# A change to a kernel

A Trainium2 kernel in raw Bass. Each change is traced through the code before it is run; then its result is given, and at the end why.

## The inputs

From the reference program:

~~~python
D_MODEL = 1024
BATCH = 1
SEQ = 512
DEPTH = 2
HEAD_DIM = 64
FOX_HEADS = 6
DIFF_HEADS = 4
DIFF_QK_DIM = 32
DIFF_V_DIM = 64
DSA_HEADS = 6
DSA_KV_DIM = 64
IDX_HEADS = 4
IDX_DIM = 64
DSA_TOPK = 256
ROPE_THETA = 500000.0
ROPE_FRACTION = 4
Q_BLOCK = 128
NORM_EPS = 1e-6
FFN_HIDDEN = -(-8 * D_MODEL // (3 * 256)) * 256
MIX_WIDTH = FOX_HEADS * HEAD_DIM + DIFF_HEADS * DIFF_V_DIM + DSA_HEADS * HEAD_DIM
SPLIT_SIZES = (
    FOX_HEADS * HEAD_DIM,
    FOX_HEADS * HEAD_DIM,
    FOX_HEADS * HEAD_DIM,
    FOX_HEADS,
    DIFF_HEADS * 2 * DIFF_QK_DIM,
    DIFF_HEADS * 2 * DIFF_QK_DIM,
    DIFF_HEADS * DIFF_V_DIM,
    DSA_HEADS * HEAD_DIM,
    DSA_KV_DIM,
    DSA_KV_DIM,
    IDX_HEADS * IDX_DIM,
    IDX_DIM,
    IDX_HEADS,
)
IN_WIDTH = sum(SPLIT_SIZES)
GRID_W = 64
CTX_LEN = 256
ROPE_THETA_2 = 10000.0
A_HEADS = 8
A_KV_HEADS = 2
A_WINDOW = 128
A_BLOCK = 128
B_HEADS = 8
B_Q_LORA = 384
B_KV_LORA = 256
B_NOPE = 64
B_ROPE = 32
B_V = 64
B_BLOCK = 128
def setup_inputs(seed=0):
    out = dict(first_inputs(seed))
    for name, value in second_inputs(seed + 1).items():
        if name != "x":
            out[name + "_2"] = value
    return out
def setup_inputs(seed=0):
    import zlib
    import numpy as np
    out = dict(_drawn_inputs(seed))
    spreads = {}
    factors = {'attn_norm': 4.018,
     'fox_qn': 8.0,
     'fox_kn': 8.0,
     'diff_qn': 8.0,
     'diff_kn': 8.0,
     'diff_lk1': 4.837,
     'diff_lq2': 2.741,
     'diff_subln': 8.0,
     'dsa_qn': 8.0,
     'dsa_kn': 8.0,
     'ffn_norm': 4.813,
     'ctx_2': 3.185,
     'ada_b_2': 8.0,
     'norm_g_2': 8.0,
     'a_sink_2': 8.0,
     'b_q_norm_g_2': 8.0,
     'b_w_uq_2': 5.306,
     'b_kv_norm_g_2': 8.0,
     'c_rpb_2': 8.0}
    for name, (base, spread) in spreads.items():
        noise = np.random.default_rng([zlib.crc32(name.encode()), seed]).standard_normal(out[name].shape)
        drawn = base * np.exp(spread * noise) if base else spread * noise
        out[name] = __import__('jax').numpy.asarray(drawn.astype(out[name].dtype))
    for name, factor in factors.items():
        out[name] = (out[name] * factor).astype(out[name].dtype)
    return out
~~~

## The kernel

This version passes the check below. Parts that the changes do not touch are left out, as marked.

~~~python
from contextlib import ExitStack
import numpy as np
import concourse.bass as bass
from concourse import mybir
F32 = mybir.dt.float32
F32R = mybir.dt.float32r
ALU = mybir.AluOpType
ACT = mybir.ActivationFunctionType
AX = mybir.AxisListType
ds = bass.ds
P = 128
DM = 1024
KD = DM // P
S = 512
# ... lines 15 to 22 left out
NA = NT + NC
# ... lines 24 to 59 left out
def shape_tables():
# ... lines 61 to 71 left out
    col = np.arange(64)
# ... lines 73 to 96 left out
class Base(dict):
    def add(self, counts, times=1):
# ... lines 99 to 105 left out
class Chain:
    def __init__(self, sem):
        self.sem, self.n = sem, 1
    def step(self, ins):
        self.n = self.n + 1
        return ins.then_inc(self.sem, 1)
    def wait(self, e):
        if self.n != 1:
            e.wait_ge(self.sem, self.n)
def build_program(nc, I, consts, out):
    ctx = ExitStack()
    with ctx:
# ... lines 118 to 130 left out
        sink = fixed("sink", [P, 8])
# ... lines 132 to 151 left out
        R = X0 + KD * S * 4
# ... lines 153 to 232 left out
        bias2 = [at(f"bias2_{i}", [P, 2, 16, 64], F32, (R, R2 + 16384)[i]) for i in range(2)]
# ... lines 234 to 263 left out
        TAIL = B1 + 68352
        z_unit = at("z_unit", [P, S], F32, TAIL)
        inv_stage2 = at("inv_stage2", [P, NT, P], F32, TAIL + 2048)
        neg_max2, sums2, sums_inv2, sink_part, max2 = (at(n, [P, 96], F32, TAIL + 4096 + 384 * i) for i, n in enumerate(
            ("neg_max2", "sums2", "sums_inv2", "sink_part", "max2")))
        seed2 = sink_part
        vecs = at("vecs", [127, P], F32, R + 19000 - 19000 % 32)
        pad_rows = at("pad_rows", [CH, 16, 128], F32, PJ_END + 24576)
        ps = ctx.enter_context(nc.psum_tensor("ps", [P, 8, 512], F32))
        flat = ps[:].rearrange("p b c -> p (b c)")
# ... lines 274 to 283 left out
        sig = Signals()
        sig.x_loaded = semaphore("x_loaded")
        sig.x_half0 = semaphore("x_half0")
        sig.x_half1 = semaphore("x_half1")
        sig.consts = semaphore("consts")
        sig.pad_done = semaphore("pad_done")
        sig.pad_store = semaphore("pad_store")
        sig.out_stored = semaphore("out_stored")
        sig.out_scaled = semaphore("out_scaled")
        sig.w_high_done = semaphore("w_high_done")
        sig.w_low_done = semaphore("w_low_done")
        sig.w_used = semaphore("w_used")
        sig.bank_done = semaphore("bank_done")
        sig.evac_act = semaphore("evac_act")
        sig.evac_vec = semaphore("evac_vec")
        sig.sq_ready = semaphore("sq_ready")
        sig.sq_added = semaphore("sq_added")
        sig.ctx_copied = semaphore("ctx_copied")
        sig.gate_scaled = semaphore("gate_scaled")
        sig.silu_scaled = semaphore("silu_scaled")
        sig.sum_step = semaphore("sum_step")
        sig.root_ready = semaphore("root_ready")
        sig.inv_ready = semaphore("inv_ready")
        sig.full_ready = semaphore("full_ready")
        sig.part_high = semaphore("part_high")
        sig.part_low = semaphore("part_low")
        sig.ctx_part = semaphore("ctx_part")
        sig.staged_ready = semaphore("staged_ready")
        sig.qk_bank = semaphore("qk_bank")
        sig.qk_ready = semaphore("qk_ready")
        sig.scores_ready = semaphore("scores_ready")
        sig.max_ready = semaphore("max_ready")
        sig.probs_ready = semaphore("probs_ready")
        sig.probs_turned = semaphore("probs_turned")
        sig.turned_ready = semaphore("turned_ready")
        sig.turned_second = semaphore("turned_second")
        sig.sum_inverse = semaphore("sum_inverse")
        sig.o_ready = semaphore("o_ready")
        sig.o_done = semaphore("o_done")
        sig.eps_ready = semaphore("eps_ready")
        sig.parts_squared = semaphore("parts_squared")
        sig.parts_summed = semaphore("parts_summed")
        sig.parts_rooted = semaphore("parts_rooted")
        sig.parts_ready = semaphore("parts_ready")
        sig.gate_signed = semaphore("gate_signed")
        sig.gate_logs = semaphore("gate_logs")
        sig.gate_ready = semaphore("gate_ready")
        sig.gates_summed = semaphore("gates_summed")
        sig.gate_copied = semaphore("gate_copied")
        sig.gate_low = semaphore("gate_low")
        sig.idx_rotated = semaphore("idx_rotated")
        sig.z_store0 = semaphore("z_store0")
        sig.z_store1 = semaphore("z_store1")
        sig.z_load0 = semaphore("z_load0")
        sig.silu_ready = semaphore("silu_ready")
        sig.prod_ready = semaphore("prod_ready")
        sig.bias_load0 = semaphore("bias_load0")
        sig.bias_load1 = semaphore("bias_load1")
        sig.bias_masked = semaphore("bias_masked")
        sig.pool_prep = semaphore("pool_prep")
        sig.mod_ready = semaphore("mod_ready")
        sig.side_landed = semaphore("side_landed")
        sig.ada_landed0 = semaphore("ada_landed0")
        sig.ada_landed1 = semaphore("ada_landed1")
        sig.ada_half = semaphore("ada_half")
        sig.ada_added = semaphore("ada_added")
        sig.ada_done = semaphore("ada_done")
        sig.ada_taken = semaphore("ada_taken")
        sig.cond_ready = semaphore("cond_ready")
        sig.x_turned = semaphore("x_turned")
        sig.w_gated = semaphore("w_gated")
        sig.gate_stored = semaphore("gate_stored")
        sig.gate_landed = semaphore("gate_landed")
        sig.x_copied = semaphore("x_copied")
        sig.idx_staged = semaphore("idx_staged")
        sig.idx_turned = semaphore("idx_turned")
        sig.idx_copied = semaphore("idx_copied")
        sig.idx_scores = semaphore("idx_scores")
        sig.idx_relu = semaphore("idx_relu")
        sig.idx_used = semaphore("idx_used")
        sig.combined = semaphore("combined")
        sig.inverse_wide = semaphore("inverse_wide")
        sig.qk_high = semaphore("qk_high")
        sig.wide_ready = semaphore("wide_ready")
        sig.o_scaled = semaphore("o_scaled")
        sig.fold_ready = semaphore("fold_ready")
        sig.fold_taken = semaphore("fold_taken")
        sig.pair_squared = semaphore("pair_squared")
        sig.pair_summed = semaphore("pair_summed")
        sig.pair_rooted = semaphore("pair_rooted")
        sig.pair_inverse = semaphore("pair_inverse")
        sig.pair_wide = semaphore("pair_wide")
        sig.pair_done = semaphore("pair_done")
        sig.keep_ready = semaphore("keep_ready")
        sig.half_scored = semaphore("half_scored")
        sig.sink_ready = semaphore("sink_ready")
        sig.sink_exp = semaphore("sink_exp")
        sig.rope_staged = semaphore("rope_staged")
        sig.keys_staged = semaphore("keys_staged")
        sig.pair_staged = semaphore("pair_staged")
# ... lines 384 to 386 left out
            ctx.enter_context(nc.semaphore(n)) for n in ("vec_steps", "act_steps", "pool_steps", "pe_steps", "sp_steps"))
        stands_alone = ctx.enter_context(nc.semaphore("stands_alone"))
        def alone(e):
            e.sem_inc(stands_alone, 1)
# ... lines 391 to 441 left out
        class Product(Stage):
# ... lines 443 to 473 left out
            def spots(self, i, nk):
                tiles = list(self.order())
# ... lines 476 to 557 left out
        class Modulation:
# ... lines 559 to 566 left out
            def multiply(self, e, B, g, half, ch):
# ... lines 568 to 570 left out
                for k in range(4 * half, 4 * half + 4):
                    ch.wait(e)
                    for v in range(2):
                        acc, w, c = ada_acc[:, 2 * (g % 2) + v, :], ada_w[:, k, :], cond[:, k, v:v + 1]
                        if k == 0:
                            ins = e.tensor_scalar(acc, w, c, None, ALU.mult)
                        else:
                            ins = e.scalar_tensor_tensor(out=acc, in0=w, scalar=c, in1=acc, op0=ALU.mult, op1=ALU.add)
# ... lines 579 to 584 left out
            def total(self, e, B, g):
                e.wait_ge(sig.ada_added, B["ada_added"] + g + 1)
                e.wait_ge(sig.ada_taken, B["ada_taken"] + g)
                for m in range(self.SHARE):
                    for v in range(2):
                        mm = e.matmul(ps[:, 7, 2 * m + v:2 * m + v + 1], ada_acc[:, 2 * (g % 2) + v, m * P:(m + 1) * P], ones[:, 0:1],
                                      start=True, stop=True)
                mm.then_inc(sig.ada_done, 1)
# ... lines 593 to 608 left out
        class InProduct(Product):
# ... lines 610 to 696 left out
            scored = [(3, 0, 1), (3, 0, 2), (3, 1, 1), (4, 0, 0), (4, 0, 2), (4, 1, 0)]
# ... lines 698 to 772 left out
            def prepare(self, e, B, L, ch):
# ... lines 774 to 782 left out
                ch.wait(e)
# ... lines 784 to 786 left out
            def gate_signs(self, e, B, ch):
                zf, az, lg, mn = self.gate_fields()
                self.evacuated(e, B, 1)
                ch.wait(e)
                ch.step(e.tensor_tensor(zf, proj[:, :, FF:FF + FH], bc(self.row("fox_fb").unsqueeze(1), [P, NT, FH]), ALU.add))
                ch.wait(e)
                ch.step(e.tensor_scalar(mn, zf, 0.0, None, ALU.min))
                e.scalar_tensor_tensor(out=az, in0=zf, scalar=-1.0, in1=zf, op0=ALU.mult, op1=ALU.max).then_inc(sig.gate_signed, 1)
            def gate_sums(self, e, B, L, ch):
# ... lines 796 to 798 left out
                ch.wait(e)
# ... lines 800 to 802 left out
                ch.wait(e)
# ... lines 804 to 816 left out
            def stage_index(self, e, B, ch):
                for c, heads in ((IQ, IH), (IK, 1)):
                    ins = self.turn(e, ch, proj[:, :, c:c + heads * 64].rearrange("p t (h w) -> p t h w", h=heads), heads, 64)
                    if c == IQ:
                        ins.then_inc(sig.idx_rotated, 1)
# ... lines 822 to 824 left out
                ch.wait(e)
                e.tensor_copy(idx_keys[:].rearrange("p t (c w) -> p t c w", c=2),
                              bc(proj[:, :, IK:IK + 64].unsqueeze(2), [P, NT, 2, 64])).then_inc(sig.idx_staged, 1)
            def sum_squares(self, e, B, p):
# ... lines 829 to 831 left out
                e.reduce_sum(x.table(0), s4, AX.X).then_inc(sig.parts_summed, 1)
            def scale(self, e, B, ch, p):
# ... lines 834 to 836 left out
                ch.wait(e)
                v = x.view()
                ch.step(e.tensor_tensor(v, v, bc(x.table(280).unsqueeze(3), [P, NT, x.heads, x.width]), ALU.mult))
                ch.wait(e)
                for n, (name, c, heads) in enumerate(x.gains):
                    y = x.view(c, heads)
                    ins = e.tensor_tensor(y, y, bc(self.row(name).unsqueeze(1).unsqueeze(1), [P, NT, heads, x.width]), ALU.mult)
                    if x.turn or n < len(x.gains) - 1:
                        ch.step(ins)
                if x.turn:
                    ins = self.turn(e, ch, v, x.heads, x.width)
                ins.then_inc(sig.parts_ready, 1)
            def weigh_index(self, e, B, ch, n):
                t, c = self.rounds[n]
                w, sc = (t + 1) * P, score_tile(t)
                for half in range(2):
                    m, h = 2 * n + half, 2 * c + half
                    e.wait_ge(sig.idx_relu, B["idx_relu"] + m + 1)
                    if m == 0:
                        ch.wait(e)
                    else:
                        e.wait_ge(sig.idx_used, B["idx_used"] + m)
                    add = cst("causal")[:, 512 - w:512] if h == 0 else sc
                    e.scalar_tensor_tensor(out=sc, in0=relu_s[:, m % 4, 0:w], scalar=proj[:, t, IW + h:IW + h + 1],
                                           in1=add, op0=ALU.mult, op1=ALU.add).then_inc(sig.idx_used, 1)
# ... lines 862 to 953 left out
        class AddOut(Evac):
# ... lines 955 to 960 left out
            def vector(self, e, B, L, st, i, ch):
                follow, last = Base(B), self.follow and i == st.groups - 1
                follow.add(st.counts)
                for n, m, t0, nt in st.order():
# ... lines 965 to 967 left out
                    if self.gate is None:
                        e.tensor_tensor(x, ps[:, bank, 0:nt], x, ALU.add).then_inc(sig.evac_vec, 1)
                    else:
                        g = mod[:, self.gate, 16 + k, (0 if t0 == 0 else 1):(1 if t0 == 0 else 2)]
                        e.scalar_tensor_tensor(out=x, in0=ps[:, bank, 0:nt], scalar=g, in1=x, op0=ALU.mult, op1=ALU.add).then_inc(sig.evac_vec, 1)
# ... lines 973 to 997 left out
        class LatentOut(Evac):
            GROUP = (0, 0, 0, 1, 1)
# ... lines 1000 to 1012 left out
            def scalar(self, e, B, L, st, i, ch):
                e.wait_ge(sig.combined, B["combined"])
                for n, m, t0, nt in st.order():
# ... lines 1016 to 1019 left out
                    ins = e.activation(self.squared(c)[:, t0:t0 + nt], src, ACT.Square)
                    if t0:
                        ins.then_inc(sig.sq_ready, 1)
                    e.activation(lat_hi[:, c, t0:t0 + nt], src, ACT.Copy, scale=self.gain(c)).then_inc(sig.part_high, 1)
            def vector(self, e, B, L, st, i, ch):
                ch.wait(e)
# ... lines 1026 to 1030 left out
            def gpsimd(self, e, B, L, st, i, ch):
                n = 0
                for m in range(st.tiles):
                    c = self.k0 + m
                    if self.added(c):
# ... lines 1036 to 1039 left out
                        total = lat_sum[:, self.GROUP[c], :]
                        e.tensor_tensor(total, total, self.squared(c), ALU.add).then_inc(sig.sq_added, 1)
# ... lines 1042 to 1055 left out
        class QueriesUp(Product):
# ... lines 1057 to 1070 left out
            def scalar(self, e, B, L, ch):
                for b, i, odd in self.each(B):
                    self.cuts(e, b, i, odd, cut_high)
                    if i == 0:
                        bank = self.bank(0, 6)
                        e.wait_ge(sig.sum_step, B["sum_step"] + 1)
                        for g, size in enumerate((QL, KVL)):
                            ins = e.activation(lat_inv[:, g, :], ps[:, bank, g * NA:g * NA + NA], ACT.Sqrt, scale=1.0 / size, bias=eps_col[:, 0:1])
                        ins.then_inc(sig.root_ready, 1)
# ... lines 1080 to 1089 left out
        class KeysIn(Product):
# ... lines 1091 to 1093 left out
            def sync(self, e, B, L, ch):
                w = I["ab_in_w_2"][0]
                for j in range(2):
                    e.wait_ge(sig.w_low_done, B["piece"] + j + 1)
                    dst = w_raw[j][:, 0:4 * 288].rearrange("p (k c) -> p k c", k=4)
                    e.dma_start(dst[:, :, 256:288], by_k(w, 4 * j, 4, slice(KR, KR + 32))).then_inc(sig.side_landed, 16)
                    e.wait_ge(sig.side_landed, B["side_landed"] + 16 * (j + 1))
                    e.dma_start(dst[:, :, 0:256], by_k(w, 4 * j, 4, slice(KA, KA + 256))).then_inc(landed[j], 16)
# ... lines 1102 to 1265 left out
        class Gained(Stage):
# ... lines 1267 to 1295 left out
            def gpsimd(self, e, B, L, ch):
                for k in range(1, KD):
# ... lines 1298 to 1300 left out
                    e.tensor_tensor(square_sum[:], square_sum[:], self.squares_[:, k % 2, :], ALU.add).then_inc(sig.sq_added, 1)
# ... lines 1302 to 1312 left out
            def root(self, e, B, dst, src):
                e.wait_ge(sig.sum_step, B["sum_step"] + 1)
                e.activation(dst, src, ACT.Sqrt, scale=1.0 / DM, bias=eps_col[:, 0:1]).then_inc(sig.root_ready, 1)
# ... lines 1316 to 1357 left out
        class WideUnit:
            def __init__(self, kind, group, head, chunk, t0, tiles, q, k, value, q_low=None, k_low=None):
                self.q_low, self.k_low = q_low, k_low
                self.kind, self.group, self.head, self.chunk, self.t0, self.tiles = kind, group, head, chunk, t0, tiles
                self.q, self.k, self.value = q, k, value
                self.cols = len(tiles) * P
        class WidePairs(Stage):
            ORDER = (("H0", 0), ("T1", 0), ("T1", 1), ("H0", 1), ("T1", 2), ("H1", 0), ("H0", 2), ("H1", 1), ("T0", 0), ("H1", 2), ("T0", 1), ("T0", 2))
            def __init__(self, units, turns, first_turn, prologue, o_all, vector_banks, grid=False, lows=()):
                self.units, self.turns, self.first_turn, self.prologue = units, turns, first_turn, prologue
                self.o_all, self.vector_banks, self.grid, self.lows = o_all, vector_banks, grid, lows
                self.probs, self.probs_t = (probs3, probs_t3) if grid else (probs2, probs_t2)
                self.steps = []
                for u, x in enumerate(units):
                    if x.tiles[0][2]:
                        self.steps += [(u, (j,)) for j in range(len(x.tiles))]
                    else:
                        self.steps.append((u, tuple(range(len(x.tiles)))))
                self.col = [0]
                for _, js in self.steps:
                    self.col.append(self.col[-1] + 2 * len(js))
                self.first, self.final = {}, {}
                for s, (u, _) in enumerate(self.steps):
                    self.first.setdefault(u, s)
                    self.final[u] = s
                self.ends = {s: u for u, s in self.final.items()}
                N, U = len(self.steps), len(units)
                self.N, self.U = N, U
                self.mid = {}
                for i, (it, *_) in enumerate(turns):
                    if i >= prologue:
                        self.mid.setdefault(it, []).append(i)
                self.paired = [self.local(s) and units[self.steps[s][0]].kind != "mla" for s in range(N)]
                self.rest = [self.total(s) > 512 * self.banks_of(s) for s in range(N)]
                self.sinks = sum(x.kind == "window" for x in units)
                self.spare, prior = {}, None
                for s in range(-1, N):
                    for event in [("turn", i) for i in self.mid.get(s, [])] + ([("wide", self.ends[s])] if s in self.ends else []):
                        self.spare[event] = prior
# ... lines 1397 to 1410 stand in the diff
                return self.units[self.steps[s][0]]
            def tile(self, s):
                u, js = self.steps[s]
                return self.units[u].tiles[js[0]]
            def local(self, s):
                return self.tile(s)[2] * P
            def keys(self, s):
                return self.local(s) + CTX
            def total(self, s):
                return (self.col[s + 1] - self.col[s]) * self.keys(s)
            def banks_of(self, s):
                return self.vector_banks[self.unit(s).kind]
            def base(self, s):
                return 1536 * (s % 2)
            def start(self, s):
                return self.base(s) + (512 - self.local(s) if self.local(s) else 0)
            def row(self, s, r):
                n = self.keys(s)
                return flat[:, self.start(s) + r * n:self.start(s) + (r + 1) * n]
# ... lines 1430 to 1433 left out
            def firsts(self, s):
                return min(512 * self.banks_of(s), self.total(s))
            def seconds(self, s):
                return sum(self.rest[:s])
# ... lines 1438 to 1441 left out
            def tensor(self, e, B, L, ch):
                def turn(i, bank):
# ... lines 1444 to 1448 left out
                    mm.then_inc(sig.qk_bank, 1)
                def scores(s):
                    u, js = self.steps[s]
                    x = self.units[u]
                    block, lo, nl, mask = self.tile(s)
                    n, w = self.keys(s), nl * P
                    if js[0] == 0:
                        e.wait_ge(sig.qk_ready, B["qk_ready"] + self.first_turn[x.group])
                    if s == 1:
                        e.wait_ge(sig.qk_ready, B["qk_ready"] + self.prologue)
# ... lines 1459 to 1477 left out
                    else:
                        for where, n in self.ORDER:
                            m = int(where[1])
                            if where == "T0" and n == 0:
                                e.wait_ge(sig.half_scored, B["half_scored"] + sum(map(bool, self.paired[:s + 1])))
# ... lines 1483 to 1486 left out
                            if where == "T1" and n == 2:
                                mm.then_inc(sig.half_scored, 1)
# ... lines 1489 to 1491 left out
                    mm.then_inc(sig.scores_ready, 1)
# ... lines 1493 to 1503 left out
                def values(s):
                    u, js = self.steps[s]
# ... lines 1506 to 1510 left out
                    for c, j in enumerate(js):
                        for i in range(nb):
                            for m in range(2):
                                b = (m * len(js) + c) * nb + i
# ... lines 1515 to 1517 left out
                def wide(u):
                    self.spare_bank(e, B, ("wide", u))
                    e.wait_ge(sig.staged_ready, B["staged_ready"] + u + 1)
                    for t in range(len(self.units[u].tiles)):
# ... lines 1522 to 1525 left out
                if not self.grid:
                    keep_warm(e, 6, 4)
                for s in range(-1, self.N + 1):
                    if s == 1:
                        keep_warm(e, 6, 3)
                    if s + 1 < self.N:
                        scores(s + 1)
                    if s == 0:
                        keep_warm(e, 6, 10 if self.grid else 5)
                    if 0 <= s < self.N:
# ... lines 1536 to 1544 left out
                    if s in self.ends:
                        wide(self.ends[s])
            def scalar(self, e, B, L, ch):
                def copy_turned(i, bank):
                    _, g, dst, _, rows_, n, _, kind = self.turns[i]
                    e.wait_ge(sig.qk_bank, B["qk_bank"] + i + 1)
                    if i >= self.prologue and g >= 2:
                        last = max(s for s in range(self.N) if self.unit(s).group == g - 2)
                        e.wait_ge(sig.scores_ready, B["scores_ready"] + last + 1)
                    src = ps[0:rows_, bank, 0:n * P]
                    if kind == "two":
                        src = src.rearrange("p (m b c) -> p m b c", m=2, c=P)
                    else:
                        src = src.rearrange("p (b c) -> p b c", c=P)
# ... lines 1559 to 1571 stand in the diff
                                               bias=neg_max2[:, c:c + 1], accum_out=sums2[:, c:c + 1])
                            if t < tiles - 1:
                                ch.step(ins)
                        ins.then_inc(sig.probs_ready, 1)
                def copy_probs(s):
                    a, b = 512 * self.banks_of(s), self.total(s)
                    e.wait_ge(sig.probs_turned, B["probs_turned"] + 2 * s + 2)
                    if s >= 2:
                        e.wait_ge(sig.o_ready, B["o_ready"] + s - 1)
                    e.activation(self.probs_t[s % 2][:, a:b], flat[:, self.base(s) + a:self.base(s) + b], ACT.Copy).then_inc(sig.turned_second, 1)
                def copy_o(u):
                    x = self.units[u]
                    e.wait_ge(sig.o_ready, B["o_ready"] + self.final[u] + 1)
                    if u:
                        e.wait_ge(sig.o_scaled, B["o_scaled"] + u)
                    e.activation(o_raw2[:, 0:x.cols], ps[:, 6, 0:x.cols], ACT.Copy).then_inc(sig.o_done, 1)
                def sink_exp(u):
                    a, b = self.col[self.first[u]], self.col[self.final[u] + 1]
# ... lines 1590 to 1599 left out
                def load_bias(p):
                    for m in range(2):
                        for half in range(2):
                            e.dma_start(bias2[p % 2][64 * half:64 * half + 64, m, 1:15, :],
# ... lines 1604 to 1609 left out
                if self.grid:
                    load_bias(1)
                for s in range(-1, self.N + 1):
                    if 0 <= s < self.N and self.rest[s]:
                        copy_probs(s)
                    for i in self.mid.get(s, [])[:1]:
                        copy_turned(i, 7)
                    if s + 1 < self.N:
                        exps(s + 1)
                    for i in self.mid.get(s, [])[1:]:
                        copy_turned(i, 7)
                    if s in self.cut_at:
                        p, c = self.cut_at[s]
                        if p >= 2:
                            e.wait_ge(sig.scores_ready, B["scores_ready"] + 4 * (p - 2) + 4)
                        pair_high(e, p, c)
                    if s - 1 in self.ends:
                        copy_o(self.ends[s - 1])
                    if s + 1 in self.ends and self.grid and self.ends[s + 1] + 2 < self.U:
                        load_bias(self.ends[s + 1] + 2)
                    if s - 1 in self.ends and self.ends[s - 1] + 1 < self.U:
                        load_z(self.ends[s - 1] + 1)
                    if s + 1 in self.ends and self.units[self.ends[s + 1]].kind == "window":
                        sink_exp(self.ends[s + 1])
# ... lines 1634 to 1676 stand in the diff
                def invert(u):
                    a, b = self.col[self.first[u]], self.col[self.final[u] + 1]
                    e.wait_ge(sig.probs_ready, B["probs_ready"] + 2 * self.final[u] + 2)
                    if self.units[u].kind == "window":
                        e.wait_ge(sig.sink_exp, B["sink_exp"] + u + 1)
                        ch.step(e.tensor_tensor(sums2[:, a:b], sums2[:, a:b], sink_part[:, a:b], ALU.add))
                        ch.wait(e)
                    ch.step(e.reciprocal(sums_inv2[:, a:b], sums2[:, a:b]))
                    if u:
                        e.wait_ge(sig.inverse_wide, B["inverse_wide"] + u)
                    ch.wait(e)
                    dst = inv_stage2[:, 0:len(self.units[u].tiles), :].rearrange("p t (m d) -> p (t m) d", m=2)
                    e.tensor_copy(dst, bc(sums_inv2[:, a:b].unsqueeze(2), [P, b - a, 64])).then_inc(sig.staged_ready, 1)
                def copy_probs(s):
                    n = self.firsts(s)
                    e.wait_ge(sig.probs_turned, B["probs_turned"] + 2 * s + 1)
                    if s >= 2:
                        e.wait_ge(sig.o_ready, B["o_ready"] + s - 1)
                    e.tensor_copy(self.probs_t[s % 2][:, 0:n], flat[:, self.base(s):self.base(s) + n]).then_inc(sig.turned_ready, 1)
                def low_turned(i, bank):
# ... lines 1697 to 1699 left out
                    if kind == "two":
                        src = src.rearrange("p (m b c) -> p m b c", m=2, c=P)
                        ch.step(e.tensor_tensor(lows[0], src[:, 0], high[:, 0].bitcast(F32), ALU.subtract))
                        e.tensor_tensor(lows[1], src[:, 1], high[:, 1].bitcast(F32), ALU.subtract).then_inc(sig.qk_ready, 1)
                    else:
                        e.tensor_tensor(lows, src.rearrange("p (b c) -> p b c", c=P), high.bitcast(F32), ALU.subtract).then_inc(sig.qk_ready, 1)
# ... lines 1706 to 1708 left out
                def gate_wide(u):
# ... lines 1710 to 1715 left out
                    if self.grid:
                        z = backwards(z)
                        w, i = (y.rearrange("p (r c) -> p r c", c=64) for y in (w, i))
                    e.tensor_tensor(w, i, z, ALU.mult).then_inc(sig.wide_ready, 1)
                if not self.grid:
                    for kv in range(2):
                        key = qkv_a[:, :, 512 + 64 * kv:576 + 64 * kv]
                        e.tensor_copy(key_stage[kv][:].rearrange("p t (c w) -> p t c w", c=2),
                                      bc(key.unsqueeze(2), [P, NA, 2, 64])).then_inc(sig.keys_staged, 1)
                for i in range(self.prologue):
                    low_turned(i, i)
                for s in range(-1, self.N + 1):
                    if self.grid and s == self.N:
                        gate_piece(e, {n: B[n] for n in ("gate_landed", "pair")}, 1, gate_row, 3)
                    if s - 1 in self.ends:
                        gate_wide(self.ends[s - 1])
# ... lines 1732 to 1742 stand in the diff
                        p, c = self.cut_at[s]
                        pair_low(e, B, p, c, 2 * (p - 1) + c + 1)
                    if not self.grid and self.N - 6 <= s < self.N - 2:
                        low_part(s - self.N + 6)
            def gpsimd(self, e, B, L, ch):
                if not self.grid:
                    e.tensor_copy(kvx[:, :, :, 128:160], bc(k_rope.unsqueeze(2), [P, NA, BH, 32])).then_inc(sig.rope_staged, 1)
                else:
                    e.wait_ge(sig.bias_load1, B["bias_load1"] + 64)
                    mask_bias(e, 1)
                for u, x in enumerate(self.units):
                    e.wait_ge(sig.wide_ready, B["wide_ready"] + u + 1)
                    e.wait_ge(sig.o_done, B["o_done"] + u + 1)
                    e.tensor_tensor(self.o_all[:, x.chunk, x.t0:x.t0 + x.cols], o_raw2[:, 0:x.cols], wide2[:, 0:x.cols], ALU.mult).then_inc(sig.o_scaled, 1)
                    p = u + 2
                    if self.grid and p < self.U:
# ... lines 1759 to 1769 left out
        def pair_low(e, B, p, c, n):
            src, high, low = pair_parts(p, c)
            e.wait_ge(sig.qk_high, B["qk_high"] + n)
            e.tensor_tensor(low, src, high.bitcast(F32), ALU.subtract).then_inc(sig.qk_ready, 1)
        class PairAhead(Stage):
            counts = {"qk_high": 2, "qk_ready": 2}
# ... lines 1776 to 1786 left out
        def mask_bias(e, p):
            b = bias2[p % 2][:, :, 1:15, :]
            cm = con[:, CONST_AT["colmask"][0]:CONST_AT["colmask"][1]].unsqueeze(1).unsqueeze(1).to_broadcast([P, 2, 14, 64])
            e.tensor_tensor(b, b, cm, ALU.add).then_inc(sig.bias_masked, 1)
        class BiasAhead(Stage):
            counts = {"bias_load0": 64, "bias_masked": 1}
            aside = True
            def scalar(self, e, B, L, ch):
                for m in range(2):
                    for half in range(2):
                        e.dma_start(bias2[0][64 * half:64 * half + 64, m, 1:15, :], bias_source(m, half)).then_inc(sig.bias_load0, 16)
            def gpsimd(self, e, B, L, ch):
                e.wait_ge(sig.bias_load0, B["bias_load0"] + 64)
# ... lines 1800 to 1807 left out
        class Start(Stage):
# ... lines 1809 to 1814 left out
            def sync(self, e, B, L, ch):
# ... lines 1816 to 1825 left out
                e.dma_start(sink[:], bass.AP(I["a_sink_2"].tensor, 0, [[0, P], [1, 8]])).then_inc(sig.consts, 16)
# ... lines 1827 to 1868 left out
                ch.step(e.tensor_copy(band_r[:, 0:P], cst("before")))
                ch.step(e.tensor_copy(band_r[:, P:3 * P], cst("causal")[:, 256:512]))
            def scalar(self, e, B, L, ch):
                e.dma_start(con[:, 0:P], consts[:, 0:P]).then_inc(sig.x_loaded, 16)
                for name, w in VEC_ROWS:
                    src = I[name]
                    flat = src.rearrange("a b -> (a b)") if len(src.shape) == 2 else src
                    e.dma_start(vecs[VEC_AT[name]:VEC_AT[name] + w, :], flat.rearrange("(k p) -> k p", p=P)).then_inc(sig.x_loaded, 16)
# ... lines 1877 to 1882 left out
        def bc(a, shape):
            return a.to_broadcast(shape)
        def rotate(e, ch, x1, x2, c, s, tmps):
            a, b, c2, d = tmps
            ch.wait(e)
# ... lines 1888 to 1891 left out
            ch.wait(e)
# ... lines 1893 to 1897 left out
        def top_round(e, ch, t):
            ch.wait(e)
            alone(e)
            ch.step(e.max(top8[:], score_tile(t)))
            ch.wait(e)
# ... lines 1903 to 1911 left out
        class CausalPairs(Stage):
# ... lines 1913 to 1915 left out
            def __init__(self):
                self.units, self.turns, self.first_turn = [], [], []
                col = lambda c: (lambda t: proj[:, t, c:c + P])
# ... lines 1919 to 1931 left out
                N, U = len(self.steps), len(self.units)
# ... lines 1933 to 1957 left out
            def final(self, u):
# ... lines 1959 to 1968 left out
            def tensor(self, e, B, L, ch):
                def turn(i):
# ... lines 1971 to 1976 left out
                    mm.then_inc(sig.qk_bank, 1)
                def scores(s):
                    u, t = self.steps[s]
                    x, n = self.units[u], (t + 1) * P
                    if t == 0:
                        e.wait_ge(sig.qk_ready, B["qk_ready"] + self.first_turn[x.group][1])
# ... lines 1983 to 1998 left out
                    mm.then_inc(sig.scores_ready, 1)
# ... lines 2000 to 2059 left out
            def scalar(self, e, B, L, ch):
                def copy_turned(i):
                    _, dst, _, g = self.turns[i]
                    e.wait_ge(sig.qk_bank, B["qk_bank"] + i + 1)
                    if g >= 2:
                        e.wait_ge(sig.scores_ready, B["scores_ready"] + self.first_turn[g - 1][0])
                    e.activation(dst[:], ps[:, 7, :], ACT.Copy).then_inc(sig.qk_ready, 1)
                def exps(s):
                    u, t = self.steps[s]
                    n = (t + 1) * P
                    e.wait_ge(sig.max_ready, B["max_ready"] + s + 1)
                    if s >= 3:
                        e.wait_ge(sig.probs_turned, B["probs_turned"] + s - 2)
                    for m in range(2):
                        c = 2 * s + m
                        ins = e.activation(probs1[s % 3][:, m, 0:n], ps[:, self.bank(s, m), 0:n], ACT.Exp,
                                           bias=neg_max[:, c:c + 1], accum_out=sums[:, c:c + 1])
                        if m == 0:
                            ch.step(ins)
                    ins.then_inc(sig.probs_ready, 1)
                def copy_probs(s):
                    u, t = self.steps[s]
                    n = (t + 1) * P
                    e.wait_ge(sig.probs_turned, B["probs_turned"] + s + 1)
                    if s >= 2:
                        e.wait_ge(sig.o_ready, B["o_ready"] + s - 1)
                    e.activation(probs_t1[s % 2][:, :, 0:n], self.both(s, n), ACT.Copy).then_inc(sig.turned_second, 1)
# ... lines 2087 to 2093 left out
                def copy_o(u):
                    e.wait_ge(sig.o_ready, B["o_ready"] + self.final(u) + 1)
# ... lines 2096 to 2107 left out
                def root():
                    e.wait_ge(sig.pair_summed, B["pair_summed"] + 1)
                    e.activation(pair_root[:], ps[:, 7, 0:16], ACT.Sqrt, scale=1.0 / 64, bias=eps_col[:, 0:1]).then_inc(sig.pair_rooted, 1)
# ... lines 2111 to 2129 left out
            def vector(self, e, B, L, ch):
                def maxima(s):
                    u, t = self.steps[s]
                    e.wait_ge(sig.scores_ready, B["scores_ready"] + s + 1)
                    e.tensor_reduce(out=neg_max[:, 2 * s:2 * s + 2], in_=self.both(s, (t + 1) * P), op=ALU.max, axis=AX.X,
                                    negate=True).then_inc(sig.max_ready, 1)
                def invert(u):
                    s0, s1 = 2 * NT * u, 2 * NT * (u + 1)
                    e.wait_ge(sig.probs_ready, B["probs_ready"] + self.final(u) + 1)
                    ins = e.reciprocal(sums_inv[:, s0:s1], sums[:, s0:s1])
                    if self.units[u].kind == "diff":
                        ch.step(ins)
                        ch.wait(e)
                        second = sums_inv[:, s0:s1].rearrange("p (t m) -> p t m", m=2)[:, :, 1]
                        ins = e.tensor_scalar(second, second, lam[:, 5:6], None, ALU.mult)
                    ins.then_inc(sig.sum_inverse, 1)
                def keep(t):
                    ch.wait(e)
# ... lines 2148 to 2177 left out
            def gpsimd(self, e, B, L, ch):
# ... lines 2179 to 2181 left out
                e.tensor_copy(keys_twice[:].rearrange("p t (c w) -> p t c w", c=2),
                              bc(key.unsqueeze(2), [P, NT, 2, 64])).then_inc(sig.keys_staged, 1)
                def add_halves(u):
# ... lines 2185 to 2188 left out
                    e.tensor_tensor(o_diff[half, n // 2, :], wide1[u % 2][half, :], fold_part[half, :], ALU.add).then_inc(sig.fold_taken, 1)
# ... lines 2190 to 2212 left out
        class ContextIn(Stage):
# ... lines 2214 to 2219 left out
            def rows(self, e, B, ch):
# ... lines 2221 to 2223 left out
                ch.wait(e)
# ... lines 2225 to 2245 left out
        class ModNorm(Stage):
# ... lines 2247 to 2261 left out
            def cut_chunk(self, e, B, k):
                for src, nt, t0, v in self.summed if k else ():
# ... lines 2264 to 2266 left out
                    total = mod_sum[:, t0:t0 + nt]
                    e.tensor_tensor(total, total, self.squared(k, t0, nt), ALU.add).then_inc(sig.sq_added, 1)
            def cut_piece(self, e, B):
                pass
            def scalar(self, e, B, L, ch):
# ... lines 2272 to 2286 left out
                e.activation(mod_inv[:, 0:n], ps[:, self.sum_bank, 0:n], ACT.Sqrt, scale=1.0 / DM, bias=eps_col[:, 0:1]).then_inc(sig.root_ready, 1)
                for k in range(KD):
                    e.wait_ge(sig.full_ready, B["full_ready"] + k + 1)
                    for src, nt, t0, v in self.halves:
                        ins = e.activation(h2_hi[:, k, t0:t0 + nt], mod_full[:, k % 2, t0:t0 + nt], ACT.Identity, bias=self.shift(k, v))
                    ins.then_inc(sig.part_high, 1)
# ... lines 2293 to 2311 left out
            def vector(self, e, B, L, ch):
# ... lines 2313 to 2315 left out
                for a, b in ((0, NT), (NT, NA)):
                    e.tensor_copy(mod_stage[:, a:b, :], bc(mod_inv[:, a:b].unsqueeze(2), [P, b - a, P])).then_inc(sig.staged_ready, 1)
                def full(k):
# ... lines 2319 to 2322 left out
                    for src, nt, t0, v in self.halves:
                        if k == 0:
                            e.wait_ge(sig.inverse_wide, B["inverse_wide"] + v + 1)
                        ins = e.scalar_tensor_tensor(out=mod_full[:, k % 2, t0:t0 + nt], in0=src[:, k, :], scalar=self.gain(k, v),
                                                     in1=ps[:, self.wide_banks[v], 0:nt], op0=ALU.mult, op1=ALU.mult)
                    ins.then_inc(sig.full_ready, 1)
                def low(k):
                    e.wait_ge(sig.part_high, B["part_high"] + k + 1)
                    for src, nt, t0, v in self.halves:
                        ins = e.scalar_tensor_tensor(out=h2_lo[:, k, t0:t0 + nt], in0=mod_full[:, k % 2, t0:t0 + nt], scalar=self.shift(k, v),
                                                     in1=h2_hi[:, k, t0:t0 + nt].bitcast(F32), op0=ALU.add, op1=ALU.subtract)
                    ins.then_inc(sig.part_low, 1)
# ... lines 2335 to 2356 left out
        class Rotary2(Stage):
# ... lines 2358 to 2361 left out
            def vector(self, e, B, L, ch):
                for n, (x, h, pr, f) in enumerate(self.parts):
                    cs, sn = (bc(cst(g + f).rearrange("p (t d) -> p t d", t=NT).unsqueeze(2), [P, NT, h, pr]) for g in ("cos", "sin"))
                    tmps = [self.tmp[:, i, :, 0:h * pr].rearrange("p t (h d) -> p t h d", h=h) for i in range(4)]
                    ins = rotate(e, ch, x[:, :, :, :, 0], x[:, :, :, :, 1], cs, sn, tmps)
# ... lines 2367 to 2382 left out
        class RowsProduct(WideProduct):
# ... lines 2384 to 2405 left out
            def scalar(self, e, B, L, ch):
# ... lines 2407 to 2416 left out
                for t in range(NT):
# ... lines 2418 to 2420 left out
                    e.activation(out_inv[:, t:t + 1], out_sum[:, 2 * t + 1:2 * t + 2], ACT.Sqrt, scale=1.0 / DM,
                                 bias=out_base[:, t:t + 1]).then_inc(sig.root_ready, 1)
# ... lines 2423 to 2565 left out
        grid = WidePairs(*grid_units(), o_all3, {"grid": 1}, grid=True)
# ... lines 2567 to 2618 left out
        def enter(e, B, before, but=()):
            for n in sorted({n for s in before for n, v in s.counts.items() if v and n not in STREAM + but}):
                e.wait_ge(sems[n], B[n])
        def run(e, engine, ch, barrier=True):
# ... lines 2623 to 2707 left out
~~~

## The check

Each version is built for the chip and then run in the instruction-level simulator with its race detector on. The run must end, and the outputs must be finite and agree with the reference within bounds. A version can fail by a data race, a semaphore race, a deadlock, NaN or inf, wrong values, a read of memory that it has not written, or a refusal by the build. The simulator fills memory that was never written with NaN and refuses most reads of bytes that still belong to an earlier tile.

## Change 1, to the kernel above

~~~diff
--- before.py
+++ after.py
@@ -1397,14 +1397,14 @@
                         prior = ("qk_ready" if event[0] == "turn" else "wide_ready", event[1] + 1)
                 self.cut_at = {4 * p - 4 + c: (p, c) for p in range(1, U) for c in range(2)} if grid else {}
                 T = len(turns)
-                self.counts = {"qk_bank": T, "qk_ready": T + len(self.cut_at), "scores_ready": N, "half_scored": sum(map(bool, self.paired)), "max_ready": N,
+                self.counts = {"qk_bank": T, "qk_ready": T + len(self.cut_at), "scores_ready": N, "half_scored": sum(map(bool, self.paired)), "max_ready": 2 * N,
                                "probs_ready": 2 * N, "probs_turned": 2 * N, "turned_ready": N, "turned_second": sum(self.rest), "o_ready": N,
                                "o_done": U, "inverse_wide": U, "wide_ready": U, "o_scaled": U, "staged_ready": U,
                                "qk_high": T + len(self.cut_at), "z_load0": 16 * U, "sink_ready": self.sinks, "sink_exp": self.sinks}
                 if not grid:
                     self.counts.update({"part_high": 4, "part_low": 4})
                 if grid:
-                    self.counts.update({"bias_load0": 64 * (U // 2 - 1), "bias_load1": 64 * (U // 2), "bias_masked": U - 1, "max_ready": 2 * N})
+                    self.counts.update({"bias_load0": 64 * (U // 2 - 1), "bias_load1": 64 * (U // 2), "bias_masked": U - 1})
                 else:
                     self.counts.update({"keys_staged": 2, "rope_staged": 1})
             def unit(self, s):
@@ -1559,13 +1559,10 @@
                     e.activation(dst, src, ACT.Copy).then_inc(sig.qk_high, 1)
                 def exps(s):
                     n, tiles = self.keys(s), len(self.steps[s][1])
-                    if not self.grid:
-                        e.wait_ge(sig.max_ready, B["max_ready"] + s + 1)
                     if s >= 2:
                         e.wait_ge(sig.probs_turned, B["probs_turned"] + 2 * s - 2)
                     for m in range(2):
-                        if self.grid:
-                            e.wait_ge(sig.max_ready, B["max_ready"] + 2 * s + m + 1)
+                        e.wait_ge(sig.max_ready, B["max_ready"] + 2 * s + (m + 1 if self.grid else 2))
                         for t in range(tiles):
                             r, c = m * tiles + t, self.col[s] + 2 * t + m
                             ins = e.activation(self.probs[s % 2][:, r * n:(r + 1) * n], self.row(s, r), ACT.Exp,
@@ -1634,43 +1631,38 @@
                     if not self.grid and self.N - 6 <= s < self.N - 2:
                         high_part(s - self.N + 6)
             def vector(self, e, B, L, ch):
-                def maxima(s):
+                def maxima(s, m):
                     x, (u, js) = self.unit(s), self.steps[s]
-                    n, tiles, two = self.keys(s), len(js), slice(self.col[s], self.col[s + 1])
-                    e.wait_ge(sig.scores_ready, B["scores_ready"] + s + 1)
+                    n, tiles, c = self.keys(s), len(js), slice(self.col[s] + m, self.col[s + 1], 2)
+                    if m == 0:
+                        e.wait_ge(sig.scores_ready, B["scores_ready"] + s + 1)
                     if not self.grid:
-                        scored, top, own = flat[:, self.start(s):self.start(s) + self.total(s)], neg_max2[:, two], sink[:, x.head:x.head + 2]
-                        if tiles == 1:
-                            scored, by_head = scored.rearrange("p (m n) -> p m n", m=2), top
-                        else:
-                            scored = scored.rearrange("p (m t n) -> p m t n", m=2, t=tiles)
-                            by_head, top = top.rearrange("p (t m) -> p m t", m=2), top.rearrange("p (t m) -> p t m", m=2)
-                            own = bc(own.unsqueeze(1), [P, tiles, 2])
-                        ins = e.tensor_reduce(out=by_head, in_=scored, op=ALU.max, axis=AX.X, negate=True)
+                        at = self.start(s) + m * tiles * n
+                        ins = e.tensor_reduce(out=neg_max2[:, c], in_=flat[:, at:at + tiles * n].rearrange("p (t n) -> p t n", t=tiles),
+                                              op=ALU.max, axis=AX.X, negate=True)
                         if x.kind == "window":
                             ch.step(ins)
                             ch.wait(e)
-                            ins = e.scalar_tensor_tensor(out=top, in0=own, scalar=-1.0, in1=top, op0=ALU.mult, op1=ALU.min)
+                            ins = e.scalar_tensor_tensor(out=neg_max2[:, c], in0=bc(sink[:, x.head + m:x.head + m + 1], [P, tiles]), scalar=-1.0,
+                                                         in1=neg_max2[:, c], op0=ALU.mult, op1=ALU.min)
                         ins.then_inc(sig.max_ready, 1)
                         return
-                    b = self.base(s)
-                    ch.step(e.tensor_reduce(out=seed2[:, two], in_=flat[:, b + 512:b + 1024].rearrange("p (m n) -> p m n", m=2),
-                                            op=ALU.max, axis=AX.X))
-                    j = js[0]
-                    if j == 0:
-                        e.wait_ge(sig.bias_masked, B["bias_masked"] + u)
+                    b, j, two = self.base(s), js[0], slice(self.col[s], self.col[s + 1])
+                    if m == 0:
+                        ch.step(e.tensor_reduce(out=seed2[:, two], in_=flat[:, b + 512:b + 1024].rearrange("p (m n) -> p m n", m=2),
+                                                op=ALU.max, axis=AX.X))
+                        if j == 0:
+                            e.wait_ge(sig.bias_masked, B["bias_masked"] + u)
+                        ch.wait(e)
+                    a = flat[:, b + 1024 * m:b + 1024 * m + 512]
+                    bias = bias2[u % 2][:, m, 7 - 2 * j:15 - 2 * j, :].rearrange("p r c -> p (r c)")
+                    alone(e)
+                    ch.step(e.tensor_tensor_reduce(a, a, bias, 1.0, seed2[:, c], ALU.add, ALU.max, max2[:, c]))
                     ch.wait(e)
-                    for m in range(2):
-                        a = flat[:, b + 1024 * m:b + 1024 * m + 512]
-                        bias = bias2[u % 2][:, m, 7 - 2 * j:15 - 2 * j, :].rearrange("p r c -> p (r c)")
-                        c = slice(2 * s + m, 2 * s + m + 1)
-                        alone(e)
-                        ch.step(e.tensor_tensor_reduce(a, a, bias, 1.0, seed2[:, c], ALU.add, ALU.max, max2[:, c]))
-                        ch.wait(e)
-                        e.tensor_scalar(neg_max2[:, c], max2[:, c], -1.0, None, ALU.mult).then_inc(sig.max_ready, 1)
+                    e.tensor_scalar(neg_max2[:, c], max2[:, c], -1.0, None, ALU.mult).then_inc(sig.max_ready, 1)
                 def sink_in(u):
                     x, a, b = self.units[u], self.col[self.first[u]], self.col[self.final[u] + 1]
-                    e.wait_ge(sig.max_ready, B["max_ready"] + self.final[u] + 1)
+                    e.wait_ge(sig.max_ready, B["max_ready"] + 2 * self.final[u] + 2)
                     view = lambda t: t[:, a:b].rearrange("p (t m) -> p t m", m=2)
                     e.tensor_tensor(view(sink_part), view(neg_max2), bc(sink[:, x.head:x.head + 2].unsqueeze(1), [P, len(x.tiles), 2]),
                                     ALU.add).then_inc(sig.sink_ready, 1)
@@ -1732,11 +1724,13 @@
                     if s in self.ends:
                         invert(self.ends[s])
                     if s + 1 < self.N:
-                        maxima(s + 1)
+                        maxima(s + 1, 0)
+                    if 0 <= s < self.N:
+                        copy_probs(s)
+                    if s + 1 < self.N:
+                        maxima(s + 1, 1)
                     if s + 1 in self.ends and self.units[self.ends[s + 1]].kind == "window":
                         sink_in(self.ends[s + 1])
-                    if 0 <= s < self.N:
-                        copy_probs(s)
                     for i in self.mid.get(s, []):
                         low_turned(i, 7)
                     if s in self.cut_at:
~~~

### Trace

**Step 1. Hunks.**
- 1a: `counts["max_ready"]` becomes `2 * N` for every `WidePairs`; the grid override goes.
- 1b: `exps` on the Activation queue. One `max_ready` wait per m, value `2 * s + (m + 1 if self.grid else 2)`; the early wait of the non-grid case goes. It touches PSUM rows, `neg_max2`, `probs`, `sums2`.
- 1c: `maxima(s, m)` on Vector, one half per call. It touches `neg_max2`, `seed2`, `max2`, `bias2`, `sink`, `flat`.
- 1d: `sink_in` waits `2 * self.final[u] + 2`.
- 1e: Vector order becomes `maxima(s+1, 0)`, `copy_probs(s)`, `maxima(s+1, 1)`, `sink_in`.

**Step 2. Semaphore arithmetic (1a, 1b, 1d).** Does every path give 2 increments per step? In the non-grid path `ins.then_inc(sig.max_ready, 1)` runs once per call, two calls per s. In the grid path the final `tensor_scalar` increments once per call. So 2 per step:
- s=0 reaches 2, s=5 reaches 12, s=N-1 reaches 2N, equal to the count.
- Non-grid `exps(0)` waits 2 for both m, `exps(5)` waits 12, the last 2N.
- Grid `exps(5)` waits 11, then 12.

`sink_in` for final step f waits 2f+2, reached by the `maxima(f, 1)` issued just before it. The only incrementer is Vector, in order. Another printed waiter, `CausalPairs`, starts from its own base. The numbers agree.

**Step 3. Column slices (1c).** `exps` reads column `self.col[s] + 2 * t + m`. The new slice `slice(self.col[s] + m, self.col[s + 1], 2)` with col[s]=4 and tiles=2 gives 4,6 for m=0 and 5,7 for m=1: tiles elements each. With tiles=1 it gives {4} and {5}. For m=1 the span is odd (4+1 to 6), so the count must round up; ordinary NumPy-like slicing does so. The slicing code is not printed, which leaves a small risk of a shape refusal.

**Step 4. Source rows (1c, non-grid).** `at = self.start(s) + m * tiles * n`, and `row(s, r)` starts at `start + r * n` with `r = m * tiles + t`. Window, local 384: n=640, start=base+128. m=0 reads base+128..768, m=1 reads base+768..1408. Those are exactly rows 0 and 1. With two tiles and n=256, m=0 is 0..512 and m=1 is 512..1024. Output is [P, tiles], input [P, tiles, n] reduced over X. One PSUM tensor input on Vector, output in SBUF: legal.

**Step 5. Window sink.** Does the in-place minimum read a stale maximum? The Vector page warns that a same-engine read after write is not safe without a semaphore. `ch.step(ins)` and `ch.wait(e)` stand between reduce and `scalar_tensor_tensor`. The value is min(-sink, -max), with `x.head + m` matching the former pair `x.head:x.head + 2`. `sink` is loaded in `Start`. Both inputs and the output start at partition 0, hence in one quadrant. The half m=1 writes other columns, and the non-grid exps begin only after both halves, so no Activation read overlaps these writes.

**Step 6. Grid halves.** For s=3, base=1536. m=0: the reduce writes `seed2[:, 6:8]` from banks 4's 512 columns; `bias_masked` is awaited if j==0; `ch.wait` follows; `tensor_tensor_reduce` on bank 3; `ch.wait`; the negate. m=1: no fresh seed, but column 7 was covered by the first `ch.wait`. `b` and `j` are now set on every call. The bias wait was passed earlier on this same queue. The scalar `seed2[:, c]` is [P, 1]. After the second reduce, `ch.wait(e)` precedes reading `max2`. Every read has its ordering.

**Step 7. Bank clash in the grid.** Activation may start `exps(s)` m=0 at 2s+1 while Vector still has m=1 ahead. Row 0 is base..base+768, the first two banks; Vector m=1 touches `b + 1024..b + 1536`, the third bank. The PSUM page makes bank × quadrant the hazard; they differ. Can TensorE transposes of the first probabilities hit bank 3 of the set early? Lines 1493 to 1503 are left out. A `turned` block in the set's third bank would also meet Activation's m=1 read, which follows max 2s+2; any wait protecting that read also protects Vector's work. The first copy is `firsts` = 512 columns, the first bank only.

In the non-grid case both halves' maxima finish before either exp, so nothing overlaps there.

**Step 8. The moved copy.** Vector copies base(s) between halves on base(s+1): s=0 uses banks 0-2 against 3-5. Does it wait on something that needs `maxima(s+1, 1)`? It waits `probs_turned` 2s+1, which needs `exps(s)`, which needs `max_ready` up to 2s+2, issued at the previous iteration. It also waits `o_ready` s-1, older still. Activation at s runs `copy_probs(s)`, the first `copy_turned`, then `exps(s+1)`; the last needs the later half, but printed `exps(s)` is ahead of all that. Mid turns that wait on `low_turned` of the same s needed `copy_probs(s)` first before the change too; the copy is now only earlier. For s=-1 there is no copy; for s=N-1 only the copy. No cycle is found in the printed lines; lines 1536 to 1544 are left out.

**Step 9. Was the old order a guarantee?** Formerly `turned_ready` s+1 implied that the maxima of step s+1 were finished. Who might use it? TensorE may then write base(s) for `scores(s+2)`, while pending maxima are on base(s+1): disjoint. Values and spare work use banks 6 and 7. Transposes of s+1 depend on `probs_ready`, hence on exps and their maxima. `load_bias` for the finished unit follows `exps(s+1)`, whose m=1 waited 2(s+1)+2, so `bias2` was already read. `seed2` aliases `sink_part`, but both are used only by Vector and the window sink exp, in different stages. No reader loses its order.

**Step 10. Sink and tail.** `sink_in` moved after the copy; Activation's `sink_exp` stands after `exps(s+1)`, and the copy does not need it. `neg_max2` from the earlier steps of the unit is covered by the 2·final+2 wait. `invert` runs an iteration later as before.

**Step 11. Weighing.** No fault stands on the printed lines. The riskiest new access is the grid's second `tensor_tensor_reduce`, delayed past a copy while exp m=0 runs; it is closed by `b + 1024 * m` lying in the third bank and by `exps` waiting `2 * s + m + 1`. Remaining doubt: the stepped slice with an odd span and the unseen tensor order. The forecast is a pass.

Verdict before the run: it passes the check (chance of passing: 87 in 100).

### Result

The version passed the check. It also gave the right result on a Trainium2 chip.

## Why change 1 passed

A near version failed with a data race:

~~~text
PsumBankConflict: PSUM bank conflict (core 0): Activation READ(ps) and the earlier DVE READ(ps) both use PSUM bank 1, partitions 0-31, and nothing orders them: the earlier instruction is DVE instruction #1151 and engine Activation is only synchronized with DVE instructions through #1150.
Prior Instruction I-6538 : DVE TensorReduce out=[dt.float32@neg_max2_195_set+1:[[96, 128], [2, 1]]] in=[dt.float32@ps_set+768:[[4096, 128], [512, 1], [1, 512]]] op=AluOpType.max axis=AxisListType.X negate=True  update:S[vec_steps]++1
[cut]
~~~

From that version to this one:

~~~diff
--- before.py
+++ after.py
@@ -1563,5 +1563,5 @@
                         e.wait_ge(sig.probs_turned, B["probs_turned"] + 2 * s - 2)
                     for m in range(2):
-                        e.wait_ge(sig.max_ready, B["max_ready"] + 2 * s + m + 1)
+                        e.wait_ge(sig.max_ready, B["max_ready"] + 2 * s + (m + 1 if self.grid else 2))
                         for t in range(tiles):
                             r, c = m * tiles + t, self.col[s] + 2 * t + m
~~~

The easiest place to break is the non-grid wait in `exps`: `2 * s + (m + 1 if self.grid else 2)`. Splitting the maxima makes each half increment `max_ready`, and outside the grid the two head rows are packed back to back. The near run's Vector reduce reads 512 columns from `ps_set+768`. With `at = self.start(s) + m * tiles * n` that is m=1, start 256 and n=512. Row 0 is columns 256 to 767 and row 1 is 768 to 1279, so both use bank 1 (columns 512 to 1023).

The near version waited only `2 * s + m + 1`. `exps` for m=0 could therefore read row 0 while Vector still reduced row 1. The message says this: Activation is synchronized through #1150, and the reduce is #1151. Waiting 2s+2 puts both reduces before the first exp. For a window unit, the reduce's `ch.step(ins)` and `ch.wait(e)` come before the increment.

The grid may keep `m + 1`: row 0 is base to base+767, the first two banks, and Vector's pending half is at `b + 1024 * m`, the third.

The rule comes from the message and from the Trainium skill's PSUM page: two engines in one bank and quadrant collide, even when both only read.

The trace in hindsight. The forecast was right. Step 7 decided it: the grid's pending half lies in the third bank, and outside the grid "both halves' maxima finish before either exp". Step 4's example already had the danger in its numbers: with n=640 the rows meet at base+768, inside the set's second bank. The trace never drew that out, and Step 11 ranked the grid's access as riskiest, while the near version broke outside the grid. Step 3's doubt about the stepped slice with an odd span is settled by the pass. Steps 7 and 8 rested partly on left-out TensorE lines; the pass shows no conflict and no cycle there.

To carry over. When a reduction over packed PSUM rows is split so that another engine may start on one part, compute the banks of each part. If two parts share a bank and quadrant, the consumer's accesses there and the producer's reads of it must be ordered one way or the other (here, the first exp after both reduces), even when both engines only read.
